# A change to a kernel

A Trainium2 kernel in raw Bass. Each change is traced through the code before it is run; then its result is given, and at the end why.

## The inputs

From the reference program:

~~~python
D_MODEL = 2048
BATCH = 1
SEQ = 256
DEPTH = 2
DEC_BATCH = 8
DEC_SEQ = 1
PAST_LEN = 2048
PAGE_SIZE = 128
HEAD_DIM = 128
N_MIX_HEADS = D_MODEL // HEAD_DIM
N_MEM_HEADS = 4
N_SELF_HEADS = N_MIX_HEADS - N_MEM_HEADS
KV_A = 2
G_A = N_SELF_HEADS // KV_A
KV_B = 4
G_B = N_SELF_HEADS // KV_B
IDX_HEADS = 16
IDX_DIM = 64
TOPK_MAX = 256
N_MEM = 256
N_GROUPS = 4
EXPERTS_PER_GROUP = 4
N_EXPERTS = N_GROUPS * EXPERTS_PER_GROUP
TOP_IN_GROUP = 2
D_EXPERT = D_MODEL // 4
Q_BLOCK = 128
N_A_LAYERS = (DEPTH + 1) // 2
N_B_LAYERS = DEPTH // 2
DN_ALPHA = (2 * DEPTH) ** 0.25
DN_BETA = (8 * DEPTH) ** -0.25
LN_EPS = 1e-5
NEG_INF = -1e30
FORGET_BIAS = 4.0
QS = N_SELF_HEADS * HEAD_DIM
QM = N_MEM_HEADS * HEAD_DIM
KA = KV_A * HEAD_DIM
KB = KV_B * HEAD_DIM
QI = IDX_HEADS * IDX_DIM
SPLIT_A = (QS, QS + KA, QS + 2 * KA, QS + 2 * KA + QI, QS + 2 * KA + QI + IDX_DIM,
           QS + 2 * KA + QI + IDX_DIM + IDX_HEADS)
COLS_A = SPLIT_A[-1] + QM
COLS_B = SPLIT_B[-1] + QM
~~~

The reference program's inputs, by name, type and shape:

~~~text
x_prompt: float32 [1, 256, 2048]
x_sample: float32 [8, 1, 2048]
mem_prompt: float32 [1, 256, 2048]
cache_a_k: float32 [1, 160, 128, 2, 128]
cache_a_v: float32 [1, 160, 128, 2, 128]
cache_a_ik: float32 [1, 160, 128, 64]
cache_b_k: float32 [1, 160, 128, 4, 128]
cache_b_v: float32 [1, 160, 128, 4, 128]
cache_b_lf: float32 [1, 160, 128, 12]
cache_mem_k: float32 [2, 8, 256, 4, 128]
cache_mem_v: float32 [2, 8, 256, 4, 128]
page_table: int32 [8, 16]
w_in_a: float32 [1, 2048, 3664]
w_in_b: float32 [1, 2048, 3084]
b_f: float32 [1, 12]
w_mem_kv: float32 [2, 2048, 1024]
w_o: float32 [2, 2048, 2048]
ln1_g: float32 [2, 2048]
ln1_b: float32 [2, 2048]
ln2_g: float32 [2, 2048]
ln2_b: float32 [2, 2048]
w_r1: float32 [2, 2048, 4]
b_r1: float32 [2, 4]
w_r2: float32 [2, 4, 2048, 4]
b_r2: float32 [2, 4, 4]
w_gate: float32 [2, 16, 2048, 512]
w_up: float32 [2, 16, 2048, 512]
w_down: float32 [2, 16, 512, 2048]
~~~

## The kernel

This version passes the check below. Parts that the changes do not touch are left out, as marked.

~~~python
import concourse.bass as bass
from concourse import mybir
from contextlib import ExitStack
import numpy as np
F32 = mybir.dt.float32
BF16 = mybir.dt.bfloat16
I32 = mybir.dt.int32
ALU = mybir.AluOpType
ACT = mybir.ActivationFunctionType
AX = mybir.AxisListType
P = 128
D = 2048
KC = D // P
SEQ = 256
NB = 8
T = SEQ + NB
PAGES = 16
# ... lines 18 to 20 left out
H = 12
HM = 4
IH = 16
# ... lines 24 to 29 left out
NE = 16
# ... lines 31 to 33 left out
MAX_EXTRA = 2 * T // (CAP + 1)
MAX_QUADS = QUADS + -(-MAX_EXTRA // 4)
# ... lines 36 to 41 stand in the diff
COLS_A, COLS_B = 3664, 3084
IK_EARLY = 6
# ... lines 44 to 46 left out
def const_table():
    parts, at = [], 0
    def add(name, a):
        nonlocal at
        full = np.zeros((P, a.shape[1]), np.float32)
        full[:a.shape[0]] = a
        CONST[name] = (at, a.shape[1])
        parts.append(full)
        at += a.shape[1]
# ... lines 56 to 59 left out
    add("before", (i[:, None] < i[None, :]).astype(np.float32))
    k = np.arange(SEQ)
# ... lines 62 to 69 stand in the diff
    for b in range(NB):
# ... lines 71 to 77 left out
    j = np.arange(2 * HM)
    add("fold4", np.concatenate([(i[:, None] // 64 == j[None] // HM) &
# ... lines 80 to 86 stand in the diff
    add("entry_expert", np.broadcast_to(np.where(np.arange(ENTRIES) < NE, np.arange(ENTRIES), 0), (P, ENTRIES)))
    add("entry", np.broadcast_to(np.arange(ENTRIES - NE), (P, ENTRIES - NE)))
# ... lines 89 to 109 left out
        before = self.used[s]
# ... lines 111 to 129 left out
def step_kernel(nc, i, o):
    with ExitStack() as ctx:
        sems = {}
        def S(name):
            if name not in sems:
                sems[name] = ctx.enter_context(nc.semaphore(name))
            return sems[name]
        def sb(name, cols, dt=F32, rows=P):
            return ctx.enter_context(nc.sbuf_tensor(name, [rows, cols], dt))
        ring = [sb(f"ring{k}", UNIT) for k in range(RING)]
        X = sb("X", KC * T)
# ... lines 141 to 145 left out
        wr = sb("wr", KC * 20)
        ARENA = 17160
        arena = sb("arena", ARENA)
        B = [ctx.enter_context(nc.psum_tensor(f"bank{k}", [P, 512], F32)) for k in range(8)]
        def cst(name, rows=P, lo=0):
            a, n = CONST[name]
            return consts[lo:lo + rows, a:a + n]
        ident = cst("ident")
        def ar(at, n, rows=P):
            return arena[0:rows, at:at + n]
        Xc = [X[:, c * T:(c + 1) * T] for c in range(KC)]
        Ac = [AT[:, c * T:(c + 1) * T] for c in range(KC)]
        Xv = X[:, :].rearrange("p (c t) -> p c t", t=T)
# ... lines 159 to 161 left out
        lay = []
        for layer in range(2):
# ... lines 164 to 177 left out
            if layer == 0:
# ... lines 179 to 185 stand in the diff
            if layer == 1:
                a.vT = a.S[:, 0:nk * T]
            work = place(5120)
            a.KTs = work[:, 0:1024]
            a.KN = a.KTs
            a.qiT = work[:, 1024:1024 + 8 * T]
            a.LF = work[:, 1024:1024 + PAGES * P]
# ... lines 193 to 199 stand in the diff
            a.PTn = work[0:NB, 2112:2112 + P]
            a.sc = [work[:, 2240 + 512 * k:2752 + 512 * k] for k in range(3)]
# ... lines 202 to 224 left out
            a.st = place(16)
# ... lines 226 to 255 stand in the diff
        M.LE = ar(at, ENTRIES); at += ENTRIES
        M.d3 = ar(at, 12); at += 12
        M.g3 = ar(at, 12); at += 12
        M.no = ar(at, 8); at += 8
# ... lines 260 to 266 left out
        for layer in range(2):
# ... lines 268 to 278 left out
        def arrived(eng, layer, name, k=0):
# ... lines 280 to 282 left out
        def leave(mm, layer, name, k=0):
            mm.then_inc(free(layer, units[layer][name, k][0]), 1)
        def left(eng, layer, name, k=0):
            s, _, v, _ = units[layer][name, k]
# ... lines 287 to 291 left out
        def load_pages(eng, regs, sem, b, first, n, cache, dst):
            w = min(n, 8)
            for g in range(first, first + n, w):
                eng.reg_load(regs[0:w], ptab[0:1, b * PAGES + g:b * PAGES + g + w])
                for k in range(w):
# ... lines 297 to 307 stand in the diff
            sp.dma_start(consts[:, :], i["consts"]).then_inc(S("consts_in"), 16)
# ... lines 309 to 421 left out
        def _(pool):
            for layer in range(2):
                a = lay[layer]
                if layer == 0:
                    pool.memset(a.QIz, 0.0).then_inc(S("zeroed"), 1)
                else:
                    pool.wait_ge(S("ln_out"), 2 * KC)
                    pool.memset(a.LF.rearrange("p (g r) -> p g r", r=32)[:, :, 0:8], 0.0).then_inc(S("zeroed"), 1)
# ... lines 430 to 439 stand in the diff
            def bump(name, k=1):
# ... lines 441 to 497 left out
            def indexer(a):
# ... lines 499 to 510 left out
                pe.transpose(B[6][0:NB, P:P + 64], a.KI[0:64, SEQ:T], ident[0:64, 0:64]).then_inc(S("kiwi_rows"), 1)
# ... lines 512 to 514 left out
                pe.wait_ge(S("wblock_copied"), 1)
# ... lines 516 to 521 stand in the diff
                        pe.wait_ge(S("ixp_relu"), n - 1)
                    for s in range(2):
                        mm = pe.matmul(B[4 + 2 * (n % 2) + s][:, 0:SEQ],
# ... lines 525 to 543 stand in the diff
                    if j:
# ... lines 545 to 573 stand in the diff
                rows(4)
                pe.wait_ge(S("ix_rows_copied"), 5)
            def forget_gates(a):
                u = arrived(pe, 1, "f")
                for c in range(KC):
                    pe.wait_ge(S("ln_out"), KC + c + 1)
# ... lines 580 to 625 left out
                def product(g):
                    q, j, kv = groups[g]
                    pe.wait_ge(S("ks_copied"), base + 4 * g + 4)
                    if layer == 0 and g < 8 and kv == 0:
                        pe.wait_ge(S("mask_added"), j + 1)
                    for s in range(4):
                        mm = pe.matmul(B[j][32 * s:32 * s + 32, :],
                                       a.Qz[:, (kv * NB + 4 * q + s) * 32:(kv * NB + 4 * q + s + 1) * 32],
                                       a.KTk[(4 * g + s) % 6], start=(q == 0 and kv == 0),
                                       stop=(q == 1 and kv == a.nk - 1))
                        if kv == a.nk - 1 and s < per_unit:
                            leave(mm, layer, "k", per_unit * (4 * q + j) + s)
                    return mm
# ... lines 639 to 688 left out
            def attention(layer, a):
# ... lines 690 to 787 left out
                for n in range(22):
# ... lines 789 to 805 left out
                    elif n >= 3 and n % 2:
# ... lines 807 to 821 stand in the diff
                    pe.wait_ge(S(f"scatter_added_l{layer}"), n_quad * 32 + (c + 1))
                    mm = pe.matmul(B[0][:, 0:T], cst("mean"), Xc[c], start=(c == 0), stop=(c == KC - 1))
                mm.then_inc(S("ln_mean"), 1)
# ... lines 825 to 832 left out
            def mix(layer):
                k_ln = 2 * layer
                for k in range(4):
                    bank0 = 4 * (k % 2)
                    for half in range(2):
                        u = arrived(pe, layer, "o", 2 * k + half)
                        if k >= 2 and half == 0:
                            pe.wait_ge(S("mixed"), 12 * layer + 4 * (k - 1))
                        if k == 1 and half == 0:
                            pe.wait_ge(S("sums_read"), layer + 1)
                        for f in range(4):
                            for c in range(8):
# ... lines 845 to 866 stand in the diff
                    mm = pe.transpose(B[6][:, j * 80:(j + 1) * 80], u[0:80, j:j + 4 * (P - 1) + 1:4], ident[0:80, 0:80])
                leave(mm, layer, "r")
            def last_rows():
                for t in range(3):
                    rows = P if t < 2 else NB
# ... lines 872 to 915 stand in the diff
                        if q >= 4:
# ... lines 917 to 926 stand in the diff
                        slots = [moe_unit(layer, 12 * a + first + 2 * half + s, it)[0:2] for s in range(2)]
                        for slot, v in slots:
                            pe.wait_ge(full(layer, slot), v)
# ... lines 930 to 1029 left out
        def _(act):
# ... lines 1031 to 1034 left out
            def copy(out, in_, scale=1.0):
                return act.activation(out, in_, ACT.Copy, scale=scale)
# ... lines 1037 to 1057 left out
            def indexer(a):
# ... lines 1059 to 1069 left out
                for k in range(2):
                    load_ik(range(0, 3) if k == 0 else range(3, IK_EARLY))
                    slab(0, "qi", k, heads(a.qiT[:, k * 4 * T:(k + 1) * 4 * T], 4), T)
# ... lines 1073 to 1081 stand in the diff
                        act.wait_ge(S("ixp_added"), n - 1)
# ... lines 1083 to 1085 left out
                    r.then_inc(S("ixp_relu"), 1)
                def relu(j):
                    w = 512 if j < 4 else 1
                    act.wait_ge(S("ix_scores"), j + 1)
                    if j:
                        act.wait_ge(S("ix_rows"), j)
                    act.activation(a.tb[:, 0:w], (B[2 + j % 2] if j < 4 else B[4])[:, 0:w], ACT.Relu,
                                   scale=64 ** -0.5).then_inc(S("ix_relu"), 1)
                def rows(j):
# ... lines 1095 to 1108 stand in the diff
                rows(4)
            def diagonal(tile, offset, p0, rows, dims):
                v = tile[p0:p0 + rows, offset:offset + 1]
                return bass.AP(tensor=v.tensor, offset=v.offset, ap=[list(v.ap[0])] + [[s, n] for s, n in dims])
            def forget_gates(a):
# ... lines 1114 to 1121 left out
                copy(a.lfn[:, 0:2 * H], B[5][:, 0:2 * H]).then_inc(S("lf_nat"), 1)
                copy(a.lfn[0:NB, 2 * H:3 * H], B[5][0:NB, 2 * H:3 * H]).then_inc(S("lf_nat"), 1)
                copy(a.cq, B[5][:, 3 * H:5 * H], -1.0).then_inc(S("lf_nat"), 1)
                act.wait_ge(S("lf_nat"), 3)
                store(o["b_lf_p"][0, 0].rearrange("(t p) d -> p t d", p=P),
# ... lines 1127 to 1133 stand in the diff
                    dims = [(1, a.G), (4 * 32 + H, 2), (32, 4)]
                    copy(diagonal(a.Qz, kv * NB * 32 + 8 + a.G * kv, 0, P, dims),
                         src.rearrange("p h (q s) -> p h q s", s=4)).then_inc(S("qz_built"), 1)
                src = a.qmT[:, :].rearrange("p (h t) -> p h t", t=T)[:, :, SEQ:T]
                copy(diagonal(a.Qmz, 0, 0, P, [(NB * 32 + 1, HM), (32 + 4, NB)]), src).then_inc(S("qz_built"), 1)
            def sample_scores(layer, a):
                nm, rs = a.st[:, 8:10], a.st[:, 10:12]
                base, n_self = layer * KT_STEPS, NB * a.nk * 4
# ... lines 1142 to 1206 left out
            def squares(k):
                load_table(ACT.Sqrt)
                for c in range(KC):
                    act.wait_ge(S("ln_centred"), 16 * k + c + 1)
                    if 16 * k + c >= 4:
                        act.wait_ge(S("ln_square_used"), 16 * k + c - 3)
                    act.activation(M.sq[c % 4], Xc[c], ACT.Square).then_inc(S("ln_square"), 1)
                act.wait_ge(S("ln_var"), k + 1)
                act.activation(M.rstd, M.rstd, ACT.Sqrt).then_inc(S("ln_std"), 1)
                load_table(ACT.Exp)
# ... lines 1217 to 1226 left out
            def token_rows():
                for t in range(3):
                    rows = P if t < 2 else NB
                    for q in range(4):
                        n = 4 * t + q + 1
# ... lines 1232 to 1261 stand in the diff
                        copy(M.xsT[:, 512 * q:512 * (q + 1)], B[2 + q % 4][:, :]).then_inc(sm("gather_copied"), 1)
                def exp_gate(it, a):
                    for k in (2, 3):
                        slot, _, v = moe_unit(layer, 12 * a + k, it)
                        act.wait_ge(free(layer, slot), v)
# ... lines 1267 to 1270 left out
                def rows_out(it, a):
                    for q in range(4):
                        if q < 3:
                            act.wait_ge(sm("down_ready"), it * 6 + (3 * a + q + 1))
                        else:
                            for s in range(2):
                                slot, _, v = moe_unit(layer, 12 * a + 10 + s, it)
# ... lines 1278 to 1369 left out
        def _(dve):
            chain = [0]
            def link(ins):
                chain[0] += 1
                ins.then_inc(S("dve_chain"), 1)
                dve.wait_ge(S("dve_chain"), chain[0])
# ... lines 1376 to 1502 left out
            def router_weights(layer):
                dve.wait_ge(S("bias_in"), 80)
                dve.wait_ge(S("lnp_copied"), 1)
# ... lines 1506 to 1512 stand in the diff
                dve.sem_inc(S("sums_read"), 1)
            def mix(layer):
                k_ln = 2 * layer
                for k in range(3):
                    left(dve, layer, "o", 2 * k + 1)
                    for f in range(4):
# ... lines 1519 to 1538 stand in the diff
                dve.tensor_scalar(M.rstd, M.rstd, EPS, None, ALU.add).then_inc(S("ln_var"), 1)
                shift(layer, 0)
                dve.wait_ge(S("ln_std"), k_ln + 1)
                link(dve.reciprocal(M.rstd, M.rstd))
# ... lines 1543 to 1557 stand in the diff
                    dve.tensor_tensor(Xc[c], Xc[c], B[0][:, 0:T], ALU.subtract).then_inc(S("ln_centred"), 1)
                dve.wait_ge(S("ln_square_used"), 16 * (k + 1))
                dve.tensor_scalar(M.rstd, B[1][:, 0:T], EPS, None, ALU.add).then_inc(S("ln_var"), 1)
                dve.wait_ge(S("ln_std"), k + 1)
                link(dve.reciprocal(M.rstd, M.rstd))
                for c in range(KC):
                    dve.tensor_tensor(Xc[c], Xc[c], M.rstd, ALU.mult).then_inc(S("ln_normed"), 1)
            def route(layer):
                v3 = lambda x, n: x.rearrange("p (t k) -> p t k", k=n)
# ... lines 1567 to 1624 stand in the diff
                link(dve.tensor_scalar(slot, slot, -1.0, None, ALU.add))
# ... lines 1626 to 1669 left out
                def link(ins, done):
                    lk.n += 1
                    ins.then_inc(sm("quad_chain"), 1)
                    dve.wait_ge(sm("quad_chain"), done * lk.per + (lk.base + lk.n))
                def pick(done):
                    link(dve.tensor_tensor(sel12, cst("slot").unsqueeze(1).broadcast_to((P, 12, CAP)),
                                           M.d3.unsqueeze(2).broadcast_to((P, 12, CAP)), ALU.is_equal), done)
# ... lines 1677 to 1740 left out
LINKS_PER_QUAD = 12
# ... lines 1742 to 1767 left out
~~~

## The check

Each version is built for the chip and then run in the instruction-level simulator with its race detector on. The run must end, and the outputs must be finite and agree with the reference within bounds. A version can fail by a data race, a semaphore race, a deadlock, NaN or inf, wrong values, a read of memory that it has not written, or a refusal by the build. The simulator fills memory that was never written with NaN and refuses most reads of bytes that still belong to an earlier tile.

## Change 1, to the kernel above

~~~diff
--- before.py
+++ after.py
@@ -36,6 +36,7 @@
 ENTRIES = 4 * (MAX_QUADS + 1)
 CHUNKS = -(-T // CAP) - 1
 RING, UNIT = 6, 4096
+N_ITEMS = 10
 ITEMS = [("self", t, hp, P * (t + 1)) for t in range(2) for hp in range(6)] + \
         [("mem", t, hp, SEQ) for t in range(2) for hp in range(2)]
 KT_STEPS = NB * 2 * 4 + 2 * NB
@@ -62,8 +63,9 @@
     add("causal", np.concatenate([np.where(k[None] <= (i + P * t)[:, None], 0.0, NEG) for t in range(2)], 1))
     add("dist", np.concatenate([(i + P * t)[:, None] - k[None] for t in range(2)], 1))
     add("slot", np.broadcast_to(np.arange(CAP), (P, CAP)))
-    rep16 = np.zeros((IH, P))
+    rep16 = np.zeros((P, P))
     rep16[np.arange(P) % IH, i] = 1
+    rep16[64:64 + NB] = i[:NB, None] < i[None, :] % 64
     add("rep16", rep16)
     add("own16", (i[:, None] // IH == np.arange(NB)[None]).astype(np.float32))
     rep12, own12 = np.zeros((H, P)), np.zeros((P, NB))
@@ -80,7 +82,7 @@
                                  (i[:, None] % 32 == HM * (2 * m + j[None] // HM) + j[None] % HM)
                                  for m in range(NB // 2)], 1))
     add("first", np.broadcast_to(np.tile([4.0, 3.0, 2.0, 1.0], 3), (P, 12)))
-    add("valid", np.stack([np.ones(P), np.ones(P), i < NB], 1))
+    add("valid", np.stack([np.ones(P), np.ones(P), i % 64 < NB], 1))
     e, c = np.divmod(np.arange(NE * CHUNKS), CHUNKS)
     add("chunk_base", np.broadcast_to(CAP * (c + 1.0), (P, NE * CHUNKS)))
     add("chunk_expert", np.broadcast_to(e.astype(np.float32), (P, NE * CHUNKS)))
@@ -179,7 +181,6 @@
                 a.vT = place(nk * T)
             a.VN = place(2 * a.W)
             a.VNs = place(a.W, NB)
-            a.memK_at = at
             a.memK = place(HM * SEQ)
             a.memV = place(2 * 512)
             a.S = place(L1 + 3)
@@ -193,7 +194,9 @@
             a.KTk = [work[:, 512 * k:512 * k + 512] for k in range(6)]
             a.Qz = work[:, 3072:3072 + nk * NB * 32]
             a.Qmz = work[:, 4096:4096 + HM * NB * 32]
-            a.QIz = a.Qmz
+            a.KTi = [work[:, x:x + 512] for x in (0, 512, 3136, 3648, 4160)]
+            a.QIz = work[:, 4672:4672 + P]
+            a.kin = work[:, 4800:4804]
             a.mvT = a.Qmz
             a.PT = work[:, 0:PAGES * P]
             a.PTm = work[:, 2048:2112]
@@ -226,30 +229,32 @@
             lay.append(a)
         M = Lay()
         at = 0
-        M.xtok = ar(at, 3 * D); at += 3 * D
-        M.lgT = ar(at, T, 20); at += T
-        M.lg = ar(at, 60); at += 60
-        M.a4 = [ar(at + 12 * k, 12) for k in range(8)]; at += 96
-        M.w16 = [ar(at + 48 * k, 48) for k in range(4)]; at += 192
-        M.c1 = [ar(at + 3 * k, 3) for k in range(12)]; at += 36
-        at = lay[1].memK_at
-        assert 3 * D + 648 <= at
+        M.xtok = ar(at, 3 * D)
+        parts = ar(at, 15 * D // 4).bitcast(BF16); at += 15 * D // 4
+        M.part = [[parts[:, (3 * t + k) * D:(3 * t + k + 1) * D] for k in range(3)] for t in range(2)]
+        M.part.append([parts[:, 6 * D + k * D // 2:6 * D + (k + 1) * D // 2] for k in range(3)])
         M.xsT = AT[:, 0:KC * 2 * P]
-        at += 2048
+        M.ys = ar(at, D)
+        M.rest = [ar(at + 512 * k, 512) for k in range(4)]; at += D
+        M.sel = ar(at, 3 * P).bitcast(BF16); at += 3 * P
+        M.sg = ar(at, 6 * P); at += 6 * P
         M.ex = ar(at, 512); at += 512
         M.hh = ar(at, 512); at += 512
-        M.hT = ar(at, 512); at += 1024
-        M.ys = ar(at, D); at += D
-        M.sel = ar(at, 6 * P); at += 6 * P
-        M.sg = ar(at, 6 * P); at += 6 * P
+        M.hT = ar(at, 512); at += 512
         M.sq = [ar(at + T * k, T) for k in range(4)]
         M.rstd = ar(at + 4 * T, T)
         M.ind = ar(at, (ENTRIES - NE) * NE * CHUNKS)
         assert (ENTRIES - NE) * NE * CHUNKS <= 3 * T
         M.gt = [ar(at + (3 + k) * T, T) for k in range(2)]; at += 5 * T
         M.sh = ar(at, T); at += T
-        M.wrg = ar(at, KC * 20); at += KC * 20
+        M.sqs = ar(at, T); at += T
+        M.wrg = ar(at, KC * 20 + 108); at += KC * 20 + 108
         M.lb = ar(at, 4, 20); at += 4
+        M.lgT = ar(at, T, 20); at += T
+        M.lg = ar(at, 60); at += 60
+        M.a4 = [ar(at + 12 * k, 12) for k in range(10)]; at += 120
+        M.w16 = [ar(at + 48 * k, 48) for k in range(4)]; at += 192
+        M.c1 = [ar(at + 3 * k, 3) for k in range(12)]; at += 36
         M.cnt = ar(at, 16); at += 16
         M.fl = [ar(at + 64 * k, 64) for k in range(4)]; at += 256
         M.LB = ar(at, ENTRIES); at += ENTRIES
@@ -297,11 +302,16 @@
                     page = eng.snap(regs[k], min_val=0, max_val=N_POOL - 1)
                     eng.dma_start(dst(g + k), cache[bass.ds(page, 1)].rearrange("a p w -> (a p) w")).then_inc(sem, 16)
         def row_item(n):
-            q, t = divmod(n, 3)
-            rows = P if t < 2 else NB
-            g, h = divmod(q, 2)
-            block = M.xtok[0:rows, t * D + 1024 * g:t * D + 1024 * (g + 1)].rearrange("r (j p) -> r j p", j=8)
-            return q, t, rows, block[:, :, 64 * h:64 * (h + 1)]
+            if n < 8:
+                q, t = divmod(n, 2)
+                g, h = divmod(q, 2)
+                cols = slice(1024 * g, 1024 * (g + 1))
+            else:
+                q, t, h, cols = 3, 2, n - 8, slice(0, 1024)
+            blocks = [M.part[t][k][:, cols].rearrange("r (j p) -> r j p", j=8) for k in range(3)]
+            return q, t, [x[:, :, 64 * h:64 * (h + 1)] for x in blocks]
+        def by8(x):
+            return x.rearrange("r (j p) -> r j p", j=8)
         block = ctx.enter_context(nc.Block())
         @block.sync
         def _(sp):
@@ -430,10 +440,20 @@
                 pool.wait_ge(S("memory_done"), layer + 1)
                 pool.memset(a.Qz, 0.0).then_inc(S("zeroed"), 1)
                 pool.memset(a.Qmz, 0.0).then_inc(S("zeroed"), 1)
-                pool.wait_ge(S("mixed"), 12 * (layer + 1))
-                pool.memset(M.lg, 0.0).then_inc(S("zeroed"), 1)
-        ZERO = [1, 3, 4, 7, 8]
-        ZERO_LF = 5
+                base = N_ITEMS * layer
+                for n in range(N_ITEMS + 1):
+                    if n < N_ITEMS:
+                        _, _, out = row_item(n)
+                        pool.wait_ge(S("high_made"), base + n + 1)
+                        rest = by8(M.rest[n % 4])
+                        pool.tensor_tensor(rest, rest, out[0], ALU.subtract).then_inc(S("rest_made"), 1)
+                    if n:
+                        _, _, out = row_item(n - 1)
+                        pool.wait_ge(S("mid_made"), base + n)
+                        pool.tensor_tensor(out[2], by8(M.rest[(n - 1) % 4]), out[1], ALU.subtract)\
+                            .then_inc(S("low_made"), 1)
+        ZERO = [1, 3, 6]
+        ZERO_LF = 4
         @block.tensor
         def _(pe):
             cnt = {}
@@ -516,6 +536,11 @@
                 for k in range(2):
                     slab(0, "qi", k, Xc, T)
                 slabs_done()
+                q = a.qiT.rearrange("p (c t) -> p c t", t=T)[:, :, SEQ:T]
+                for s in range(2):
+                    mm = pe.matmul(B[0][64 * s:64 * s + 64, 0:64], ident[:, 64 - 64 * s:128 - 64 * s], q,
+                                   start=True, stop=True)
+                mm.then_inc(S("qi_swapped"), 1)
                 for n in range(16):
                     t, c = divmod(n, 8)
                     if n >= 2:
@@ -525,19 +550,18 @@
                                        a.qiT[64 * s:64 * s + 64, c * T + t * P:c * T + (t + 1) * P],
                                        a.KI[64 * s:64 * s + 64, 0:SEQ], start=True, stop=True)
                     mm.then_inc(S("ixp_scores"), 1)
-                pe.wait_ge(S("qiz_built"), 2)
+                pe.wait_ge(S("qiz_built"), 6)
                 pe.wait_ge(S("ixp_relu"), 16)
                 pe.wait_ge(S("ik_in"), 16 * PAGES * IK_EARLY)
                 late = arrived(pe, 0, "ik")
-                def product(n):
-                    j, b = divmod(n, NB)
-                    pe.wait_ge(S("kt_copied"), n + 1)
-                    if b == 0 and j >= 2:
+                def product(j):
+                    pe.wait_ge(S("kt_copied"), 4 * j + 4)
+                    if j >= 2:
                         pe.wait_ge(S("ix_relu"), j - 1)
-                    mm = pe.matmul(B[2 + j % 2][:, :], a.QIz[:, b * P:(b + 1) * P],
-                                   a.KTs[:, 512 * (n % 2):512 * (n % 2) + 512], start=(b == 0), stop=(b == NB - 1))
-                    if b == NB - 1:
-                        mm.then_inc(S("ix_scores"), 1)
+                    for g in range(4):
+                        mm = pe.matmul(B[2 + j % 2][32 * g:32 * g + 32, :], a.QIz[:, 32 * g:32 * g + 32],
+                                       a.KTi[(4 * j + g) % 5], start=True, stop=True)
+                    mm.then_inc(S("ix_scores"), 1)
                 def rows(j):
                     w = 512 if j < 4 else 1
                     pe.wait_ge(S("ix_relu"), j + 1)
@@ -545,29 +569,28 @@
                         pe.wait_ge(S("ix_rows_copied"), j)
                     pe.matmul(B[5][0:NB, 0:w], a.Wb, a.tb[:, 0:w], start=True, stop=True)\
                       .then_inc(S("ix_rows"), 1)
-                for n in range(32):
-                    j, b = divmod(n, NB)
+                for n in range(16):
+                    j, g = divmod(n, 4)
                     bump("kt")
-                    if n >= 2:
-                        pe.wait_ge(S("kt_copied"), n - 1)
+                    if n >= 3:
+                        pe.wait_ge(S("kt_copied"), n - 2)
                     for pg in range(4):
-                        keys, at = (a.IK, b * PAGES * 64) if b < IK_EARLY else (late, (b - IK_EARLY) * PAGES * 64)
-                        at += (4 * j + pg) * 64
                         for s in range(2):
-                            mm = pe.matmul(B[n % 2][64 * s:64 * s + 64, pg * P:(pg + 1) * P],
+                            b = 2 * g + s
+                            keys, at = (a.IK, b * PAGES * 64) if b < IK_EARLY else (late, (b - IK_EARLY) * PAGES * 64)
+                            at += (4 * j + pg) * 64
+                            mm = pe.matmul(B[(0, 1, 6)[n % 3]][64 * s:64 * s + 64, pg * P:(pg + 1) * P],
                                            keys[:, at:at + 64], ident, start=True, stop=True)
                     mm.then_inc(S("kt_ready"), 1)
-                    if n:
-                        product(n - 1)
-                        if n % NB == 1 and n > NB:
-                            rows(j - 1)
-                product(31)
-                for b in range(NB):
-                    if b == 0:
-                        pe.wait_ge(S("ixp_relu"), 16)
-                    mm = pe.matmul(B[4][:, 0:1], a.QIz[:, b * P:(b + 1) * P], a.KI[:, SEQ + b:SEQ + b + 1],
-                                   start=(b == 0), stop=(b == NB - 1))
-                    if b == 0:
+                    if n % 4 == 0 and n:
+                        product(j - 1)
+                    if n % 4 == 2 and j:
+                        rows(j - 1)
+                product(3)
+                for g in range(4):
+                    mm = pe.matmul(B[4][32 * g:32 * g + 32, 0:1], a.QIz[:, 32 * g:32 * g + 32], a.kin[:, g:g + 1],
+                                   start=True, stop=True)
+                    if g == 0:
                         leave(mm, 0, "ik")
                 mm.then_inc(S("ix_scores"), 1)
                 rows(3)
@@ -807,15 +830,15 @@
                         fold((n - 3) // 2)
                 pe.wait_ge(S("p_out_copied"), base + len(ITEMS))
                 pe.wait_ge(S("at_done"), layer + 1)
-            def squares(k, cs, logits=False):
+            def squares(k, cs):
                 for c in cs:
                     pe.wait_ge(S("ln_square"), 16 * k + c + 1)
                     pe.matmul(B[1][:, 0:T], cst("mean"), M.sq[c % 4], start=(c == 0), stop=(c == KC - 1))\
                       .then_inc(S("ln_square_used"), 1)
-                    if logits:
-                        mm = pe.matmul(B[2][0:20, 0:T], M.wrg[:, 20 * c:20 * c + 20], Xc[c], start=(c == 0), stop=(c == KC - 1))
-                        if c == KC - 1:
-                            mm.then_inc(S("ln_sums"), 1)
+            def raw_logits(layer, cs):
+                for c in cs:
+                    mm = pe.matmul(B[2][:, 0:T], M.wrg[:, 20 * c:20 * c + P], Xc[c], start=(c == 0), stop=(c == KC - 1))
+                return mm
             def layer_norm(k, n_quad):
                 layer = k // 2
                 for c in range(KC):
@@ -845,22 +868,22 @@
                                 mm = pe.matmul(B[bank0 + f][:, 0:T], u[:, c * 512 + f * P:c * 512 + (f + 1) * P],
                                                Ac[8 * half + c], start=(half == 0 and c == 0),
                                                stop=(half == 1 and c == 7))
-                            if k == 3 and half == 1 and f < 3:
-                                if f == 0:
-                                    pe.wait_ge(S("wr_scaled"), layer + 1)
-                                squares(k_ln, range(4 * f, 4 * f + 4), True)
+                            if k == 3 and half == 1 and f == 2:
+                                pe.wait_ge(S("squares_summed"), layer + 1)
+                                pe.matmul(B[1][:, 0:T], cst("mean"), M.sqs, start=True, stop=False)
+                                pe.wait_ge(S("wr_scaled"), 2 * (layer + 1))
+                                raw_logits(layer, range(12))
                         leave(mm, layer, "o", 2 * k + half)
                         if k == 0 and half == 0:
                             router_sums(layer)
                         if k == 3 and half == 0:
-                            pe.wait_ge(S("mixed"), 12 * (layer + 1))
-                            for c in range(12):
-                                mm = pe.matmul(B[0][:, 0:T], cst("mean"), Xc[c], start=(c == 0), stop=(c == 11))
-                            mm.then_inc(S("ln_mean"), 1)
+                            pe.wait_ge(S("rows_summed"), layer + 1)
+                            pe.matmul(B[0][:, 0:T], cst("mean"), M.sh, start=True, stop=True).then_inc(S("ln_mean"), 1)
                 for c in range(12, KC):
                     pe.wait_ge(S("ln_centred"), 16 * k_ln + c + 1)
                     pe.matmul(B[3][:, 0:T], cst("mean"), Xc[c], start=(c == 12), stop=(c == KC - 1))
-                    squares(k_ln, [c], True)
+                    mm = raw_logits(layer, [c])
+                squares(k_ln, range(12, KC))
             def router_weights(layer):
                 u = arrived(pe, layer, "r")
                 for j in range(4):
@@ -872,44 +895,52 @@
                     for q in range(4):
                         n = 4 * t + q + 1
                         if n > 4:
-                            pe.wait_ge(S("token_rows_copied"), 24 + n - 4)
+                            pe.wait_ge(S("token_rows_copied"), n - 4)
                         if t == 0:
                             pe.wait_ge(S("ln_out"), 3 * KC + 4 * q + 4)
                         for c in range(4):
                             mm = pe.transpose(B[2 + n % 4][0:rows, c * P:(c + 1) * P],
                                               Xc[4 * q + c][:, t * P:t * P + rows], ident)
                         mm.then_inc(S("last_rows"), 1)
-            def token_rows(layer, q):
-                pe.wait_ge(S("ln_out"), KC * 2 * layer + 4 * q + 4)
-                for n in range(3 * q, 3 * q + 3):
-                    _, t, rows, _ = row_item(n)
+            def token_rows(layer, items):
+                base = N_ITEMS * layer
+                for n in items:
+                    q, t, _ = row_item(n)
+                    pe.wait_ge(S("ln_out"), KC * 2 * layer + 4 * q + 4)
                     if n >= 3:
-                        pe.wait_ge(S("token_rows_copied"), 12 * layer + n - 2)
+                        pe.wait_ge(S("high_made"), base + n - 2)
                     for c in range(4):
-                        mm = pe.transpose(B[4 + n % 3][0:rows, c * P:(c + 1) * P],
-                                          Xc[4 * q + c][:, t * P:t * P + rows], ident)
+                        if t < 2:
+                            mm = pe.transpose(B[4 + n % 3][:, c * P:(c + 1) * P],
+                                              Xc[4 * q + c][:, t * P:(t + 1) * P], ident)
+                        else:
+                            for g in range(2):
+                                mm = pe.matmul(B[4 + n % 3][64 * g:64 * g + NB, c * P:(c + 1) * P],
+                                               Xc[8 * g + 4 * (n - 8) + c][:, SEQ:T], ident, start=True, stop=True)
                     mm.then_inc(S("token_rows"), 1)
             def experts(layer):
                 sm = lambda name: S(f"{name}_l{layer}")
                 pe.wait_ge(S("logits_copied"), layer + 1)
-                for t in range(3):
-                    rows = P if t < 2 else NB
-                    mm = pe.transpose(B[7][0:rows, 64 + 20 * t:84 + 20 * t], M.lgT[:, t * P:t * P + rows], ident[0:20, 0:20])
+                for t in range(2):
+                    pe.transpose(B[7][:, 64 + 20 * t:84 + 20 * t], M.lgT[:, t * P:(t + 1) * P], ident[0:20, 0:20])
+                for g in range(2):
+                    mm = pe.matmul(B[7][64 * g:64 * g + NB, 104:124], M.lgT[:, SEQ:T], ident[0:20, 0:20],
+                                   start=True, stop=True)
                 mm.then_inc(S("logit_rows"), 1)
-                for q in range(3):
-                    token_rows(layer, q)
+                token_rows(layer, range(6))
                 pe.wait_ge(S("chosen"), layer + 1)
                 sel = M.w16[0]
                 for t in range(4):
                     out = B[7][:, 16 * t:16 * t + 16]
                     for g in range(min(t + 1, 3)):
-                        rows = P if g < 2 else NB
-                        m = cst("before") if g == t else cst("ones")
-                        mm = pe.matmul(out, m[0:rows, :], sel[0:rows, 16 * g:16 * g + 16],
-                                       start=(g == 0), stop=(g == min(t, 2)))
+                        rows = slice(0, P) if g < 2 else slice(64, 64 + NB)
+                        m = cst("ones")[rows, :]
+                        if g == t:
+                            m = cst("before") if t < 2 else cst("rep16", NB, 64)
+                        mm = pe.matmul(out, m, sel[rows, 16 * g:16 * g + 16], start=(g == 0), stop=(g == min(t, 2)))
                 mm.then_inc(S("ranks"), 1)
-                token_rows(layer, 3)
-                pe.wait_ge(S("token_rows_copied"), 12 * (layer + 1))
+                token_rows(layer, range(6, N_ITEMS))
+                pe.wait_ge(S("low_made"), N_ITEMS * (layer + 1))
                 def gather(done):
                     pe.wait_ge(sm("chosen_slots"), done + 1)
                     for q in range(8):
@@ -917,10 +948,14 @@
                             pe.wait_ge(sm("gather_copied"), done * 8 + (q - 3))
                         for c in range(2):
                             for t in range(3):
-                                rows = P if t < 2 else NB
-                                at = t * D + (2 * q + c) * P
-                                mm = pe.matmul(B[2 + q % 4][:, c * 2 * P:(c + 1) * 2 * P], M.xtok[0:rows, at:at + P],
-                                               M.sel[0:rows, t * 2 * P:(t + 1) * 2 * P], start=(t == 0), stop=(t == 2))
+                                at = (2 * q + c) * P
+                                rows = slice(0, P)
+                                if t == 2:
+                                    rows, at = slice(64 * (q // 4), 64 * (q // 4) + NB), at % 1024
+                                for k in range(3):
+                                    mm = pe.matmul(B[2 + q % 4][:, c * 2 * P:(c + 1) * 2 * P],
+                                                   M.part[t][k][rows, at:at + P], M.sel[rows, t * 2 * P:(t + 1) * 2 * P],
+                                                   start=(t == 0 and k == 0), stop=(t == 2 and k == 2))
                         mm.then_inc(sm("gathered"), 1)
                 def gate_up(it, a, first, bank):
                     for half in range(2):
@@ -1073,9 +1108,14 @@
                 act.wait_ge(S("zeroed"), ZERO[0])
                 act.wait_ge(S("slab_copied"), 2)
                 q = a.qiT[:, 0:8 * T].rearrange("p (c t) -> p c t", t=T)[:, :, SEQ:T]
+                act.wait_ge(S("qi_swapped"), 1)
+                swapped = B[0][:, 0:64].rearrange("p (c b) -> p c b", b=NB)
                 for s in range(2):
-                    dst = diagonal(a.QIz, s, 64 * s, 64, [(2, 8), (P + IH, NB)])
-                    copy(dst, q[64 * s:64 * s + 64]).then_inc(S("qiz_built"), 1)
+                    half = slice(64 * s, 64 * s + 64)
+                    for x, odd in ((q, s), (swapped, 1 - s)):
+                        copy(diagonal(a.QIz, 16 * s + odd, 64 * s, 64, [(2, 8), (32, 4)]), x[half, :, s::2])\
+                            .then_inc(S("qiz_built"), 1)
+                    copy(a.kin[half, :], a.KI[half, SEQ + s:T:2]).then_inc(S("qiz_built"), 1)
                 for n in range(16):
                     act.wait_ge(S("ixp_scores"), n + 1)
                     if n >= 2:
@@ -1095,14 +1135,14 @@
                     w = 512 if j < 4 else 1
                     act.wait_ge(S("ix_rows"), j + 1)
                     copy(a.S[0:NB, 512 * j:512 * j + w], B[5][0:NB, 0:w]).then_inc(S("ix_rows_copied"), 1)
-                for n in range(32):
+                for n in range(16):
                     bump("kt")
                     act.wait_ge(S("kt_ready"), n + 1)
-                    copy(a.KTs[:, 512 * (n % 2):512 * (n % 2) + 512], B[n % 2][:, :]).then_inc(S("kt_copied"), 1)
-                    if n % NB == 0 and n:
-                        relu(n // NB - 1)
-                    if n % NB == 1 and n > 1:
-                        rows(n // NB - 1)
+                    copy(a.KTi[n % 5], B[(0, 1, 6)[n % 3]][:, :]).then_inc(S("kt_copied"), 1)
+                    if n % 4 == 1 and n > 1:
+                        relu(n // 4 - 1)
+                    if n % 4 == 3 and n > 4:
+                        rows(n // 4 - 1)
                 relu(3)
                 rows(3)
                 relu(4)
@@ -1127,7 +1167,7 @@
                       a.lfn[:, 0:2 * H].rearrange("p (t d) -> p t d", t=2))
                 store(o["b_lf_s"][0].rearrange("b a d -> (b a) d"), a.lfn[0:NB, 2 * H:3 * H])
             def pad_queries(layer, a):
-                act.wait_ge(S("zeroed"), ZERO[1] if layer == 0 else ZERO[3])
+                act.wait_ge(S("zeroed"), ZERO[1] if layer == 0 else ZERO[2])
                 act.wait_ge(S("slab_copied"), cnt["slab"])
                 for kv in range(a.nk):
                     src = a.qT[:, :].rearrange("p (h t) -> p h t", t=T)[:, kv * a.G:(kv + 1) * a.G, SEQ:T]
@@ -1232,30 +1272,38 @@
                         act.wait_ge(S("last_rows"), n)
                         copy(M.xtok[0:rows, t * D + 512 * q:t * D + 512 * (q + 1)], B[2 + n % 4][0:rows, :])\
                             .then_inc(S("token_rows_copied"), 1)
-                    act.wait_ge(S("token_rows_copied"), 24 + 4 * t + 4)
+                    act.wait_ge(S("token_rows_copied"), 4 * t + 4)
                     dst = o["y_prompt"][0, t * P:(t + 1) * P, :] if t < 2 else o["y_sample"].rearrange("b a d -> (b a) d")
                     store(dst, M.xtok[0:rows, t * D:(t + 1) * D])
-            def row_copies(layer, q):
-                for n in range(3 * q, 3 * q + 3):
-                    _, _, rows, out = row_item(n)
-                    act.wait_ge(S("token_rows"), 12 * layer + n + 1)
-                    src = B[4 + n % 3][0:rows, :].rearrange("r (p j) -> r j p", j=8)
-                    copy(out, src).then_inc(S("token_rows_copied"), 1)
+            def row_parts(layer, items):
+                base = N_ITEMS * layer
+                for n in items:
+                    if n < N_ITEMS:
+                        _, _, out = row_item(n)
+                        act.wait_ge(S("token_rows"), base + n + 1)
+                        if n >= 4:
+                            act.wait_ge(S("low_made"), base + n - 3)
+                        src = B[4 + n % 3][:, :].rearrange("r (p j) -> r j p", j=8)
+                        copy(by8(M.rest[n % 4]), src)
+                        copy(out[0], src).then_inc(S("high_made"), 1)
+                    if n:
+                        _, _, out = row_item(n - 1)
+                        act.wait_ge(S("rest_made"), base + n)
+                        copy(out[1], by8(M.rest[(n - 1) % 4])).then_inc(S("mid_made"), 1)
             def experts(layer):
                 sm = lambda name: S(f"{name}_l{layer}")
                 def router_exp(k):
                     act.wait_ge(S("r_shifted"), 2 * layer + k + 1)
-                    act.activation(M.a4[k], M.a4[k], ACT.Exp).then_inc(S("r_exp"), 1)
+                    act.activation(M.a4[8 + k], M.a4[k], ACT.Exp).then_inc(S("r_exp"), 1)
                 affine(2 * layer, range(0, 4))
                 router_exp(0)
                 affine(2 * layer, range(4, 8))
-                row_copies(layer, 0)
+                row_parts(layer, range(2))
                 router_exp(1)
                 affine(2 * layer, range(8, 12))
-                row_copies(layer, 1)
-                row_copies(layer, 2)
+                row_parts(layer, range(2, 4))
                 affine(2 * layer, range(12, 16))
-                row_copies(layer, 3)
+                row_parts(layer, range(4, N_ITEMS + 1))
                 def gather_copies(done):
                     for q in range(8):
                         act.wait_ge(sm("gathered"), done * 8 + (q + 1))
@@ -1506,7 +1554,9 @@
                 dve.wait_ge(S("wr_copied"), layer + 1)
                 g = lnp[:, 16 * layer:16 * layer + KC].unsqueeze(2).broadcast_to((P, KC, 20))
                 v = lambda x: x.rearrange("p (c j) -> p c j", j=20)
-                dve.tensor_tensor(v(M.wrg), v(wr[:, :]), g, ALU.mult).then_inc(S("wr_scaled"), 1)
+                link(dve.memset(M.lg[:, 40:60], 0.0))
+                dve.memset(M.wrg[:, KC * 20:], 0.0).then_inc(S("wr_scaled"), 1)
+                dve.tensor_tensor(v(M.wrg[:, 0:KC * 20]), v(wr[:, :]), g, ALU.mult).then_inc(S("wr_scaled"), 1)
                 dve.wait_ge(S("router_sums"), layer + 1)
                 link(dve.tensor_scalar(M.lb[:, 0:1], B[7][0:20, 0:1], -1.0, None, ALU.mult))
                 link(dve.tensor_tensor(M.lb[:, 1:2], B[7][0:20, 1:2], rbias[:, layer:layer + 1], ALU.add))
@@ -1519,20 +1569,33 @@
                         c = 4 * k + f
                         dve.scalar_tensor_tensor(Xc[c], Xc[c], ALPHA, B[4 * (k % 2) + f][:, 0:T], ALU.mult, ALU.add)\
                            .then_inc(S("mixed"), 1)
+                    dve.wait_ge(S("mixed"), 12 * layer + 4 * k + 4)
+                    if k == 0:
+                        link(dve.tensor_tensor(M.sh, Xc[0], Xc[1], ALU.add))
+                    for c in range(4 * k + (0 if k else 2), 4 * k + 4):
+                        link(dve.tensor_tensor(M.sh, M.sh, Xc[c], ALU.add))
                     if k == 0:
                         router_weights(layer)
-                dve.wait_ge(S("mixed"), 12 * (layer + 1))
+                dve.sem_inc(S("rows_summed"), 1)
                 dve.wait_ge(S("ln_mean"), k_ln + 1)
                 link(dve.tensor_scalar(M.sh, B[0][:, 0:T], KC / 12.0, None, ALU.mult))
                 for c in range(12):
                     dve.tensor_tensor(Xc[c], Xc[c], M.sh, ALU.subtract).then_inc(S("ln_centred"), 1)
                 for c in range(12, KC):
                     link(dve.scalar_tensor_tensor(Xc[c], Xc[c], ALPHA, M.sh, ALU.mult, ALU.subtract))
+                for c in range(12):
+                    dve.wait_ge(S("ln_square"), 16 * k_ln + c + 1)
+                    if c == 0:
+                        dve.tensor_copy(M.sqs, M.sq[0]).then_inc(S("ln_square_used"), 1)
+                    else:
+                        dve.tensor_tensor(M.sqs, M.sqs, M.sq[c % 4], ALU.add).then_inc(S("ln_square_used"), 1)
+                    dve.wait_ge(S("ln_square_used"), 16 * k_ln + c + 1)
+                dve.sem_inc(S("squares_summed"), 1)
                 left(dve, layer, "o", 7)
                 for c in range(12, KC):
                     dve.tensor_tensor(Xc[c], Xc[c], B[c - 8][:, 0:T], ALU.add).then_inc(S("ln_centred"), 1)
                 dve.wait_ge(S("ln_centred"), 16 * k_ln + KC)
-                dve.wait_ge(S("ln_sums"), layer + 1)
+                dve.wait_ge(S("ln_square_used"), 16 * k_ln + KC)
                 link(dve.tensor_copy(M.sh, B[3][:, 0:T]))
                 link(dve.tensor_tensor(M.rstd, M.sh, M.sh, ALU.mult))
                 link(dve.scalar_tensor_tensor(M.rstd, M.rstd, -1.0, B[1][:, 0:T], ALU.mult, ALU.add))
@@ -1543,15 +1606,17 @@
                 link(dve.scalar_tensor_tensor(M.lgT, M.sh[0:20, :], M.lb[:, 0:1], B[2][0:20, 0:T], ALU.mult, ALU.add))
                 link(dve.tensor_tensor(M.lgT, M.lgT, M.rstd[0:20, :], ALU.mult))
                 dve.tensor_scalar(M.lgT, M.lgT, M.lb[:, 1:2], None, ALU.add).then_inc(S("logits_copied"), 1)
+            def quarter(q):
+                return Xv[:, 4 * q:4 * q + 4, :]
+            def four(x):
+                return x.unsqueeze(1).broadcast_to((P, 4, T))
             def shift(layer, q):
-                for c in range(4 * q, 4 * q + 4):
-                    dve.tensor_tensor(Xc[c], Xc[c], M.sh, ALU.subtract).then_inc(S("ln_shifted"), 1)
+                dve.tensor_tensor(quarter(q), quarter(q), four(M.sh), ALU.subtract).then_inc(S("ln_shifted"), 1)
             def normalise(layer, q):
                 if q:
                     shift(layer, q)
-                dve.wait_ge(S("ln_shifted"), 16 * layer + 4 * q + 4)
-                for c in range(4 * q, 4 * q + 4):
-                    dve.tensor_tensor(Xc[c], Xc[c], M.rstd, ALU.mult).then_inc(S("ln_normed"), 1)
+                dve.wait_ge(S("ln_shifted"), 4 * layer + q + 1)
+                dve.tensor_tensor(quarter(q), quarter(q), four(M.rstd), ALU.mult).then_inc(S("ln_normed"), 4)
             def layer_norm(k):
                 dve.wait_ge(S("ln_mean"), k + 1)
                 for c in range(KC):
@@ -1567,58 +1632,54 @@
                 b3 = lambda x, n: x.unsqueeze(2).broadcast_to((P, 3, n))
                 normalise(layer, 0)
                 dve.wait_ge(S("logit_rows"), layer + 1)
-                dve.wait_ge(S("zeroed"), ZERO[2] if layer == 0 else ZERO[4])
                 link(dve.tensor_copy(M.lg[:, 0:40], B[7][:, 64:104]))
-                link(dve.tensor_copy(M.lg[0:NB, 40:60], B[7][0:NB, 104:124]))
+                for g in range(2):
+                    link(dve.tensor_copy(M.lg[64 * g:64 * g + NB, 40:60], B[7][64 * g:64 * g + NB, 104:124]))
                 lg = v3(M.lg, 20)
-                gp, ep, og, t4, o1, o2, tmp, el = [v3(x, 4) for x in M.a4]
+                gp, ep, og, t4, o1, o2, tmp, el, ge, ee = [v3(x, 4) for x in M.a4]
                 mx, sm_, pg, v2, w1, w2, den, f1 = M.c1[0:8]
                 first = v3(cst("first"), 4)
-                def one_hot(out, x, m):
-                    link(dve.tensor_tensor(t4, x, b3(m, 4), ALU.is_equal))
-                    link(dve.tensor_tensor(t4, t4, first, ALU.mult))
+                v4 = lambda x: x.rearrange("p (t g e) -> p t g e", t=3, g=4)
+                by_group = lambda x: x.unsqueeze(3).broadcast_to((P, 3, 4, 4))
+                by_expert = lambda x: x.unsqueeze(2).broadcast_to((P, 3, 4, 4))
+                def first_of(out):
                     link(dve.tensor_reduce(f1, t4, AX.X, ALU.max))
                     link(dve.tensor_tensor(out, t4, b3(f1, 4), ALU.is_equal))
                 link(dve.tensor_reduce(mx, lg[:, :, 0:4], AX.X, ALU.max))
                 dve.tensor_tensor(gp, lg[:, :, 0:4], b3(mx, 4), ALU.subtract).then_inc(S("r_shifted"), 1)
-                normalise(layer, 1)
-                dve.wait_ge(S("r_exp"), 2 * layer + 1)
-                link(dve.tensor_reduce(sm_, gp, AX.X, ALU.add))
-                link(dve.tensor_reduce(mx, gp, AX.X, ALU.max))
-                link(dve.reciprocal(pg, sm_))
-                link(dve.tensor_tensor(pg, pg, mx, ALU.mult))
-                one_hot(og, gp, mx)
-                for g in range(4):
-                    e = lg[:, :, 4 + 4 * g:8 + 4 * g]
-                    w = og[:, :, g:g + 1].broadcast_to((P, 3, 4))
-                    link(dve.tensor_tensor(el if g == 0 else tmp, e, w, ALU.mult))
-                    if g:
-                        link(dve.tensor_tensor(el, el, tmp, ALU.add))
+                dve.wait_ge(S("r_shifted"), 2 * layer + 1)
+                link(dve.scalar_tensor_tensor(t4, gp, 0.0, first, ALU.is_equal, ALU.mult))
+                first_of(og)
+                sel, gate, slot, t16 = M.w16
+                link(dve.tensor_tensor(v4(t16), lg[:, :, 4:20].rearrange("p t (g e) -> p t g e", g=4), by_group(og), ALU.mult))
+                link(dve.tensor_reduce(el, t16.rearrange("p (t g e) -> p t e g", t=3, g=4), AX.X, ALU.add))
                 link(dve.tensor_reduce(mx, el, AX.X, ALU.max))
                 dve.tensor_tensor(ep, el, b3(mx, 4), ALU.subtract).then_inc(S("r_shifted"), 1)
-                normalise(layer, 2)
+                dve.wait_ge(S("r_shifted"), 2 * layer + 2)
+                normalise(layer, 1)
+                link(dve.scalar_tensor_tensor(t4, ep, 0.0, first, ALU.is_equal, ALU.mult))
+                first_of(o1)
                 dve.wait_ge(S("r_exp"), 2 * layer + 2)
-                link(dve.tensor_reduce(mx, ep, AX.X, ALU.max))
-                one_hot(o1, ep, mx)
-                link(dve.scalar_tensor_tensor(ep, o1, -2.0, ep, ALU.mult, ALU.add))
-                link(dve.tensor_reduce(v2, ep, AX.X, ALU.max))
-                one_hot(o2, ep, v2)
-                link(dve.tensor_tensor(den, mx, v2, ALU.add))
+                link(dve.tensor_reduce(sm_, ge, AX.X, ALU.add))
+                link(dve.reciprocal(pg, sm_))
+                link(dve.scalar_tensor_tensor(ee, o1, -2.0, ee, ALU.mult, ALU.add))
+                link(dve.tensor_reduce(v2, ee, AX.X, ALU.max))
+                link(dve.tensor_tensor(t4, ee, b3(v2, 4), ALU.is_equal))
+                link(dve.tensor_tensor(t4, t4, first, ALU.mult))
+                first_of(o2)
+                link(dve.tensor_scalar(den, v2, 1.0, None, ALU.add))
                 link(dve.reciprocal(den, den))
-                link(dve.tensor_tensor(den, den, pg, ALU.mult))
-                link(dve.tensor_tensor(w1, mx, den, ALU.mult))
-                link(dve.tensor_tensor(w2, v2, den, ALU.mult))
+                link(dve.tensor_tensor(w1, den, pg, ALU.mult))
+                link(dve.tensor_tensor(w2, v2, w1, ALU.mult))
                 link(dve.tensor_tensor(tmp, o1, b3(w1, 4), ALU.mult))
                 link(dve.tensor_tensor(t4, o2, b3(w2, 4), ALU.mult))
                 link(dve.tensor_tensor(tmp, tmp, t4, ALU.add))
                 link(dve.tensor_tensor(o1, o1, o2, ALU.add))
                 link(dve.tensor_tensor(o1, o1, b3(cst("valid"), 4), ALU.mult))
-                sel, gate, slot = M.w16[0], M.w16[1], M.w16[2]
-                for g in range(4):
-                    w = og[:, :, g:g + 1].broadcast_to((P, 3, 4))
-                    link(dve.tensor_tensor(v3(sel, 16)[:, :, 4 * g:4 * g + 4], o1, w, ALU.mult))
-                    link(dve.tensor_tensor(v3(gate, 16)[:, :, 4 * g:4 * g + 4], tmp, w, ALU.mult))
+                link(dve.tensor_tensor(v4(sel), by_expert(o1), by_group(og), ALU.mult))
+                link(dve.tensor_tensor(v4(gate), by_expert(tmp), by_group(og), ALU.mult))
                 dve.sem_inc(S("chosen"), 1)
+                normalise(layer, 2)
                 normalise(layer, 3)
                 dve.wait_ge(S("ranks"), layer + 1)
                 link(dve.scalar_tensor_tensor(slot, B[7][:, 0:48], 1.0, sel, ALU.add, ALU.mult))
~~~

### Trace

1. Hunks in order.
- `N_ITEMS = 10`; `rep16` becomes 128 rows with a strict order table at rows 64-71; `valid` becomes `i % 64 < NB`.
- `KTi` (five slots), `QIz` (128 columns) and `kin` are placed in `work`; `memK_at` goes.
- The `M` layout is repacked: bf16 `part`, `rest` over `ys`, bf16 `sel`, new `sqs`, wider `wrg`, ten `a4`.
- `row_item` and Pool: `high_made`, `rest_made`, `mid_made`, `low_made`; `ZERO` renumbered.
- PE and ACT indexer: `qi_swapped`, 16 key steps, banks 0, 1, 6.
- PE mix: `squares_summed`, `rows_summed`, `raw_logits`.
- Token rows, logits, ranks and gather use partitions 0-7 and 64-71 for samples.
- ACT `row_parts` and `router_exp`; DVE sums, `shift`, `normalise`, router.

2. `work` columns. `KTi` covers 0-1023 and 3136-4671; `qiT` is 1024 to 1024 + 2112 = 3136; `QIz` 4672-4799; `kin` 4800-4803, under 5120. No live pair overlaps. `Qz` (from 3072) and `Qmz` (from 4096) overlap them, but their memsets wait on `memory_done`; the former `QIz = Qmz` already needed that to follow the indexer.

3. Query contents. For s=0, `ident[:, 64:128]` selects q rows 64-127 into partitions 0-63; s=1 the reverse. `QIz` column is 32g + 16s + odd + 2c. With b = 2g+s this is 16b + head, head 2c+odd. Direct q in half s supplies odd=s, swapped supplies the other. The other 16 columns of each half keep the Pool zero, so stacked keys of batches 2g and 2g+1 stay separate. `kin` takes KI columns 256+s, step 2: four values. `qiz_built` gains 3 per s, 6 in all, matching the PE wait, which also frees bank 0 before key step 0. ACT's read of KI follows `qi_swapped`, after earlier PE uses.

4. Does a five-slot ring get overwritten early? ACT copy n=5 writes slot 0, read by `product(0)`. PE issues that at n=4 after step 4, so `kt_ready` 6 comes after it; the Trainium skill says matmuls complete in program order. n=9 writes slot 4, used by step 4 in `product(1)`, issued at n=8: before `kt_ready` 10. n=13 writes slot 3, used by step 8, `product(2)` at n=12. Closed. Banks: step n waits `kt_copied` n-2, freeing step n-3. Bank 6 was an `ixp` bank, released by `ixp_relu` 16.

5. Indexer cycles. PE n=6 `rows(0)` waits `ix_relu` 1; ACT does it after copy 5, and step 5 is already issued. ACT `rows(0)` follows copy 7, whose step 7 PE issues after `rows(0)`. PE n=14 needs `ix_relu` 3 (ACT n=13) and `ix_rows_copied` 2 (ACT n=11). Tail: ACT n=15 does `rows(2)`, then `relu(3)` after `product(3)`. `ix_scores` ends at 5. No cycle. The four column groups write separate quadrants, so each `start=True` clears only its own bits.

6. Arena sums. parts 0-7679; ys/rest to 9728; sel 10112; sg 10880; ex, hh, hT 12416; the 5T block 13736; sh 14000; sqs 14264; wrg 14692; lb 14696; lgT 14960; lg 15020; a4 15140; w16 15332; c1 15368; cnt 15384; fl 15640, then small items against 17160. sq, sh, sqs, lg and wrg are written in mix. The layer placements and pending stores are left out, so no overlap with a live buffer can be shown.

7. Mix. DVE waits `mixed` to 4k+4 before each add, links every sum, then `sem_inc("rows_summed")`. The PE mean of `M.sh` equals the former 12-matmul mean. DVE accumulates the squares, waiting `ln_square_used` after each, so the first 12 increments are done before `squares_summed`; PE adds the last four only afterwards. The two producers are ordered, so no wait can be met by the wrong one. B[1] begins with `start=True` from `sqs` and ends at c=15.

8. Could PE and DVE block each other at f=2? DVE needs `ln_mean`, already issued after half 0, and ACT's squares, needing 12 `ln_centred` and, from c=4, the `ln_square_used` that DVE gives after its square c-4. It waits unit 7 only after `squares_summed`. Closed. `wrg` at c=15 reads 300-427 of 428; the pad is zeroed with its own `wr_scaled` increment, and the wait is for 2 per layer. `ln_square_used` +16 also covers B[2] and B[3], as `squares` is issued after them.

9. Row splitting. ACT n=0 writes rest and high; n=1 then waits `rest_made` 1, which Pool gives on `high_made` 1. ACT n=4 waits `low_made` 1; Pool makes it at its n=1. ACT n=10 does only mid 9. Slot n%4 is freed by `low_made` n-3. Question: `copy(by8(M.rest[n % 4]), src)` has no increment; is Pool's read ordered? The next ACT copy carries `high_made`, and the Trainium skill calls ScalarE strict FIFO. It does not state that one completion covers the earlier write, so a small doubt remains, though queue order favours it.

10. Sample rows. Items 8 and 9 write only partitions 0-7 and 64-71 of banks 6 and 4; ACT copies all 128. The others hold items 5 and 6, written and finite. Destination columns j*128 + 64h + p in row group g match gather's `rows = 64 * (q // 4)` and `at % 1024`. `sel` rows 64-71 exist since `lg` and `valid` are doubled; the ranks use `rep16` rows 64-71 over all 128 outputs with m%64. Three bf16 parts hold an fp32 significand, and bf16 `sel` is exact for 0 and 1. Hidden `sel12` lines cannot be checked.

11. Expert-phase cycle? PE items 4 and 5 precede the `chosen` wait and need `ln_out` of quarter 2, from `normalise(layer, 2)`, now after `chosen` on DVE. DVE reaches `chosen` needing `r_exp` 2, which ACT gives after `row_parts(range(2))`, needing PE items 0 and 1 only. PE item 5's `high_made` 3 follows `affine(8..12)`. The chain advances.

12. Router arithmetic. `ge` has maximum 1, so pg = 1/sum; w1 = pg/(1+v2), w2 = v2·w1: unchanged values. Broadcasts have three free dims. `ln_normed` steps by 4 per quarter, 16 over the four quarters; the Trainium skill states compute semaphores by 1, a slight build risk. `zeroed` runs 1, 2, 3 then 4, 5, 6, matching `[1, 3, 6]` and 4. `token_rows_copied` now serves only the last rows, from zero.

13. No certain fault was found. The riskiest new access is Pool's read of `M.rest`, closed by `copy(out[0], src).then_inc(S("high_made"), 1)` behind it on the same FIFO; the hidden arena placements are the remaining exposure. The forecast is a pass.

Verdict before the run: it passes the check (chance of passing: 70 in 100).

### Result

The version passed the check.

## Why change 1 passed

A near version failed with a data race:

~~~text
PsumBankConflict: PSUM bank conflict (core 0): PE WRITE(bank7) and the earlier PE WRITE(bank7) both use PSUM bank 7, partitions 0-31, and nothing orders them: the earlier instruction is PE instruction #2025 and engine PE is only synchronized with PE instructions through #2007. PSUM collision: two Tensor Engine matmuls from different row tiles (stationary operands at SBUF partitions 64 and 0, tiling mode 32x128) write the same PSUM bank quadrant (partitions 0-127 and 0-127) without ordering. The PE array runs different row tiles of one tiling mode concurrently; on trn2 this is NRT error 1004 (PSUM_COLLISION) at 4 or more fp32 columns per matmul and silently wrong sums at 1-2 columns.
[cut]
~~~

From that version to this one:

~~~diff
--- before.py
+++ after.py
@@ -934,10 +934,8 @@
                     out = B[7][:, 16 * t:16 * t + 16]
                     for g in range(min(t + 1, 3)):
-                        rows = slice(0, P if g < 2 else NB)
+                        rows = slice(0, P) if g < 2 else slice(64, 64 + NB)
                         m = cst("ones")[rows, :]
                         if g == t:
-                            m = cst("before")
-                            if t == 2:
-                                m, rows = cst("rep16", NB, 64), slice(64, 64 + NB)
+                            m = cst("before") if t < 2 else cst("rep16", NB, 64)
                         mm = pe.matmul(out, m, sel[rows, 16 * g:16 * g + 16], start=(g == 0), stop=(g == min(t, 2)))
                 mm.then_inc(S("ranks"), 1)
~~~

The easiest place to break was the rank sums in bank 7, where sample tokens now sit at partitions 64-71. For `t = 2` the last term is the order table `cst("rep16", NB, 64)`, which starts at partition 64. For `t = 3` it is `ones`. Both terms write 16-column slices of `B[7]` across all 128 partitions with no semaphore wait between them.

The near version moved to row 64 only under `g == t`. At `t = 3`, `g = 2` it kept `slice(0, NB)`, so that stationary operand started at partition 0. The message reports two matmuls with "stationary operands at SBUF partitions 64 and 0" in bank 7. The likely pair is `t = 2, g = 2` and `t = 3, g = 2`. The sums would have agreed, since both row groups hold the same sample rows; the fault is the row tile.

Here `rows = slice(0, P) if g < 2 else slice(64, 64 + NB)` gives both terms the same row tile. The Trainium skill's PSUM page states the rule: "different row tiles are not able to access the same PSUM bank at the same time", and software must order them.

Gather also uses rows 0 and 64 in one bank, at `q` and `q + 4`; there `gather_copied` is waited for at `q - 3`. The full-row matmuls issued between the two small terms did not satisfy the checker; their effect on a chip is not run.

The trace in hindsight. The forecast was right, but the trace never tested the decisive risk. Step 10 checks the `rep16` rows and the gather indices as values; it does not ask which row tiles write bank 7, and omits the `t = 3` sum. Step 13 names Pool's read of `M.rest` as riskiest and leaves the row tiles out.



The result settles, for the build and simulator only, the doubts about the uncounted `rest` copy in step 9 and the increment of 4 in step 12. Step 6 (arena placements) and step 10 (`sel12`) rested on left-out lines; the pass shows no fault there in the simulator.

To carry over. When matmul operands with few rows move to another start partition, list every matmul that writes the same PSUM bank quadrant and check that those of one tiling mode with different row tiles have a wait or an explicit drain between them, even where the values would agree.
